# A change to a kernel

A Trainium2 kernel in raw Bass. Each change is traced through the code before it is run; then its result is given, and at the end why.

## The inputs

From the reference program:

~~~python
D_MODEL = 1024
BATCH = 1
SEQ = 256
DEPTH = 1
MIX_WIDTH = D_MODEL
CONV_CH = MIX_WIDTH // 2
RWKV_CH = MIX_WIDTH - CONV_CH
RWKV_HEAD = 64
RWKV_HEADS = RWKV_CH // RWKV_HEAD
CONV_WIDTH = 31
LORA_W = 64
LORA_A = 64
LORA_G = 128
RWKV_PROJ = 3 * RWKV_CH + LORA_W + LORA_A + LORA_G
IN_PROJ = 2 * CONV_CH + RWKV_PROJ
RWKV_SPLITS = [RWKV_CH, 2 * RWKV_CH, 3 * RWKV_CH, 3 * RWKV_CH + LORA_W, 3 * RWKV_CH + LORA_W + LORA_A]
PEER_HEADS = 8
PEER_NKEYS = 128
PEER_EXPERTS = PEER_NKEYS * PEER_NKEYS
PEER_DQ = 256
PEER_TOPK = 16
PEER_CHUNK = 128
RMS_EPS = 1e-6
LN_EPS = 1e-5
GN_EPS = 64e-5
F32 = jnp.float32
HEAD_DIM = 128
DSA_HEADS = 4
MOBA_HEADS = 4
IDX_HEADS = 8
IDX_DIM = 64
DSA_TOPK_MAX = 256
MOBA_BLOCK = 256
MOBA_TOPK = 3
D_FF = -(-8 * D_MODEL // 768) * 256
ROPE_THETA = 10000.0
EPS = 1e-6
NEG = -1e30
DSA_Q_BLOCK = 128
MOBA_Q_BLOCK = 32
DSA_W = DSA_HEADS * HEAD_DIM
MOBA_W = MOBA_HEADS * HEAD_DIM
IN_W = sum(IN_SIZES)
N_MOD = 6
def setup_inputs(seed=0):
    out = dict(first_inputs(seed))
    for name, value in second_inputs(seed + 1).items():
        if name != "x":
            out[name + "_2"] = value
    return out
def setup_inputs(seed=0):
    import zlib
    import numpy as np
    out = dict(_drawn_inputs(seed))
    spreads = {}
    factors = {'norm_mix_g': 4.509,
     'conv_dw_b': 5.268,
     'conv_ln_w': 6.759,
     'conv_ln_b': 6.914,
     'rwkv_w2': 2.905,
     'rwkv_a0': 4.147,
     'rwkv_k_k': 3.416,
     'rwkv_k_a': 3.591,
     'rwkv_gn_w': 7.424,
     'rwkv_gn_b': 7.369,
     'norm_ffn_g': 8.0,
     'g_mix_norm_2': 5.077,
     'g_ffn_norm_2': 4.07,
     'g_q_dsa_2': 8.0,
     'g_k_dsa_2': 8.0,
     'g_q_moba_2': 8.0,
     'g_k_moba_2': 8.0}
    for name, (base, spread) in spreads.items():
        noise = np.random.default_rng([zlib.crc32(name.encode()), seed]).standard_normal(out[name].shape)
        drawn = base * np.exp(spread * noise) if base else spread * noise
        out[name] = __import__('jax').numpy.asarray(drawn.astype(out[name].dtype))
    for name, factor in factors.items():
        out[name] = (out[name] * factor).astype(out[name].dtype)
    return out
~~~

## The kernel

This version passes the check below. Parts that the changes do not touch are left out, as marked.

~~~python
from contextlib import ExitStack
import numpy as np
import concourse.bass as bass
from concourse import mybir
ALU = mybir.AluOpType
ACT = mybir.ActivationFunctionType
F32 = mybir.dt.float32
U32 = mybir.dt.uint32
F32R = mybir.dt.float32r
AX_X = mybir.AxisListType.X
P = 128
D = 1024
KT = D // P
T = 256
# ... lines 15 to 31 left out
SLOT = KT * 512
GRING = 8
VECS = [("ada_b", 48), ("norm_mix_g", 8), ("conv_dw_b", CT), ("conv_ln_w", CT),
        ("conv_ln_b", CT), ("rwkv_mu", NPROJ), ("rwkv_w0", CT), ("rwkv_a0", CT), ("rwkv_k_k", CT),
        ("rwkv_k_a", CT), ("rwkv_r_k", CT), ("rwkv_gn_w", CT), ("rwkv_gn_b", CT), ("norm_ffn_g", 8),
        ("final_g", 8), ("c", 8), ("c_2", 8), ("b_mod_2", 48), ("g_mix_norm_2", 8), ("g_ffn_norm_2", 8),
# ... lines 38 to 57 left out
NSLOTS = _n
# ... lines 59 to 62 left out
KEYS_AT, ROPE_AT, EARLY_ROWS = NSLOTS, NSLOTS + 1, NSLOTS + 2
DECAY = float(np.exp(np.float64(-0.5)))
ORDER_IN = (12, 13, 4, 5, 6, 7, 0, 1, 2, 3, 8, 9, 10, 11)
def shape_constants():
    c = np.zeros((P, NCONST), np.float32)
# ... lines 68 to 70 left out
    r = np.arange(P)[:, None] % C
    q = np.arange(C)[None, :]
    same = r // 16 == q // 16
    put("ident", np.eye(P))
    put("ones", 1.0)
    put("bones", np.arange(P)[:, None] // C == np.arange(P)[None, :] // C)
# ... lines 77 to 81 left out
    put("oL", (q < r) & ~same)
    put("eye", r == q)
    put("chunk", np.arange(T)[None, :] % C != 0)
    put("iota", np.arange(TOPK)[None, :])
    rope = np.zeros((P, SLOT), np.float32)
    for n, dim in enumerate((HD, 64)):
        inv = 10000.0 ** (-np.arange(0, dim, 2, dtype=np.float32) / np.float32(dim))
# ... lines 89 to 102 stand in the diff
def build(nc, xT_in, vecs_in, consts_in, slots_in, experts_in, out):
    with ExitStack() as ctx:
        def sb(name, shape, dt=F32):
            return ctx.enter_context(nc.sbuf_tensor(name, shape, dt))
        def sem(name):
            return ctx.enter_context(nc.semaphore(name))
        psum = [ctx.enter_context(nc.psum_tensor(f"bank{i}", [P, 512], F32)) for i in range(8)]
        ring_at = -(-nc.sbuf_base // 32) * 32
        ring = sb("ring", [P, RING, SLOT])
        xT = sb("xT", [P, KT, T])
        uT = sb("uT", [P, KT, T])
        mixT = sb("mixT", [P, KT, T])
# ... lines 115 to 128 left out
        def area(at, *shape, rounded=False):
            n = int(np.prod(shape))
            assert at + n <= ARENA, (at, shape)
            a = arena[:, at:at + n]
            if rounded:
                a = nc.alloc_sbuf_tensor_at(f"rounded{at}", [P, n], F32R, offset=arena_at + 4 * at)[:, :]
            if len(shape) == 1:
                return a
            names = "abcde"[:len(shape)]
            kw = {k: s for k, s in zip(names[1:], shape[1:])}
            return a.rearrange(f"p ({' '.join(names)}) -> p {' '.join(names)}", **kw)
# ... lines 140 to 142 left out
        def vcol(name, j=0, n=1):
            return vec[:, VCOL[name] + j:VCOL[name] + j + n]
        ident, ones, bones = cst("ident"), cst("ones"), cst("bones")
        slot_loaded = [sem(f"slot_loaded{i}") for i in range(RING)]
        slot_used = [sem(f"slot_used{i}") for i in range(RING)]
# ... lines 148 to 153 left out
        def load_slots(eng, first, last):
            for n in range(first, min(last, NSLOTS)):
# ... lines 156 to 158 left out
                eng.dma_start(ring[:, n % RING, 0:w], slots_in[n][:, 0:w]).then_inc(slot_loaded[n % RING], 16)
        def after(name, part=None):
            o, w = SLOTS[name]
            return o + (w if part is None else part) + RING
# ... lines 163 to 171 left out
        seq_v, seq_a, seq_g = sem("seq_v"), sem("seq_a"), sem("seq_g")
        chains = {}
        def chain(key, eng, s):
            if key not in chains:
                chains[key] = Chain(eng, s)
            chains[key].eng = eng
            return chains[key]
        GV = [(0, [SLOTS["ada"][0] + j for j in range(4)]), (0, [SLOTS["ada_b"][0] + j for j in range(4)]),
              (0, [SLOTS["ada_b"][0] + 4 + j for j in range(4)]), (1, None)]
        MOD_BANK = (6, 6, 7, 7)
        gv_out, gv_col = sem("gv_out"), sem("gv_col")
        early_loaded, early_used = [sem(f"early_loaded{j}") for j in range(4)], sem("early_used")
# ... lines 184 to 187 left out
        def pe_mod(pe, g, first, last):
            which, slots = GV[g]
# ... lines 190 to 228 left out
        nm_sq, nm_ms, nm_rstd, nm_n, nm_shift, nm_part = (sem("nm_" + x) for x in ("sq", "ms", "rstd", "n", "shift", "part"))
# ... lines 230 to 233 left out
        dots_done, wide_ready, wide_mm, wide_out = sem("dots_done"), sem("wide_ready"), sem("wide_mm"), sem("wide_out")
# ... lines 235 to 255 left out
        def act_squares(act, ready):
            for k in range(KT):
                ready(k)
                act.activation(uT[:, k, :], xT[:, k, :], ACT.Square).then_inc(nm_sq, 1)
# ... lines 260 to 264 left out
        def dve_add_square(dve, k):
# ... lines 266 to 268 left out
            dve.tensor_tensor(uT[:, 0, :], uT[:, 0, :], uT[:, k, :], ALU.add).then_inc(nm_part, 1)
# ... lines 270 to 311 left out
        c_ready, c_zero, eps_ready = sem("c_ready"), sem("c_zero"), sem("eps_ready")
        vec_ready, con_ready, x_ready = sem("vec_ready"), sem("con_ready"), sem("x_ready")
# ... lines 314 to 317 left out
        def plain_pieces(pe, n, mm):
            wait_slot(pe, n)
            for k in range(KT):
                pe.wait_ge(nm_shift, shifted[0] + k + 1)
                for i in range(PLAIN):
                    ins = pe.matmul(psum[i][:, 0:T], slot(n)[:, k, i * P:(i + 1) * P], uT[:, k, :],
                                    start=(k == 0), stop=(k == KT - 1))
                    if k == KT - 1:
                        ins.then_inc(mm, 1)
        mix_norm = Norm(gain[:, 0, :], mod1[:, 0:8])
        norms[0] = 0
        with nc.Block() as block:
            @block.sync
            def _(sp):
                sp.dma_start(vec[:], vecs_in).then_inc(vec_ready, 16)
                load_slots(sp, 0, 1)
                sp.dma_start(con[:], consts_in).then_inc(con_ready, 16)
                sp.dma_start(xT[:], xT_in).then_inc(x_ready, 16)
                load_slots(sp, 1, after("ada"))
            @block.scalar
            def _(act):
                act.wait_ge(vec_ready, 16)
                act.wait_ge(c_zero, 1)
                act.activation(csil[:, 0, :, 0], vcol("c", 0, 8), ACT.Silu).then_inc(c_ready, 1)
                act.activation(csil[:, 1, :, 0], vcol("c_2", 0, 8), ACT.Silu).then_inc(c_ready, 1)
                act.wait_ge(eps_ready, 4)
                act.preload_act_table_set("natural_log_exp_and_others")
                act.wait_ge(x_ready, 16)
                act_squares(act, lambda k: None)
                mix_norm.act_rstd(act)
                act_mod(act, 0)
            @block.tensor
            def _(pe):
                pe.wait_ge(c_ready, 2)
                pe_mod(pe, 0, 0, 2)
                pe.wait_ge(con_ready, 16)
                pe_sum_squares(pe)
                pe_mod(pe, 0, 2, KT)
                pe_mod_cols(pe, 0)
            @block.vector
            def _(dve):
                v = chain("v", dve, seq_v)
                dve.memset(csil[:], 0.0).then_inc(c_zero, 1)
                for j, e in enumerate((RMS_EPS, LN_EPS, GN_EPS, 1.0)):
                    dve.memset(epsc[:, j:j + 1], e).then_inc(eps_ready, 1)
                dve.wait_ge(vec_ready, 16)
                v(dve_mod(dve, 0))
                v(dve.scalar_tensor_tensor(gain[:, 0, :], mod1[:, 8:16], 1.0, vcol("norm_mix_g", 0, 8), ALU.add, ALU.mult))
                dve.wait_ge(x_ready, 16)
                dve.wait_ge(con_ready, 16)
# ... lines 368 to 374 left out
        split_hi, split_lo, split_xhi, split_xlo = (sem("split_" + x) for x in ("hi", "lo", "xhi", "xlo"))
        class Split:
# ... lines 377 to 399 left out
            def part(self, i):
# ... lines 401 to 419 left out
            def act_hi(self, act, i):
                if i < len(self.pieces):
                    wait_slot(act, self.pieces[i][0])
                    if i >= self.buffers:
                        act.wait_ge(self.mm, self.pieces[i - self.buffers][3] + 1)
                    act.copy(self.part(i), self.weights(i)).then_inc(self.hi_made, 1)
# ... lines 426 to 440 left out
            def pe_products(self, pe, i, dst, first_x=0, wait_x=True, late=()):
                pe.wait_ge(self.lo_made, self.base + i + 1)
                hi, lo = self.part(i), self.weights(i, True)
                for k in range(self.kts):
                    if wait_x and k % 2 == 0:
                        pe.wait_ge(split_xlo, self.xbase + (first_x + k) // 2 + 1)
                    if k in late:
                        pe.wait_ge(ff_lo, late.index(k) + 1)
# ... lines 449 to 468 left out
        rw = {x: sem("rw_" + x) for x in ("xs", "th", "sg", "lora", "sigw", "a", "g", "L", "D", "sq", "ss", "nrm",
                                          "rk", "bonus", "gout", "ssmax")}
        in_mm, in_ev, in_zero, in_glu = sem("in_mm"), sem("in_ev"), sem("in_zero"), sem("in_glu")
        cv_loaded, cv_mm, cv_ev, cv_sum, cv_sub, cv_sq, cv_sd, cv_out = (
            sem(f"cv_{x}") for x in ("loaded", "mm", "ev", "sum", "sub", "sq", "sd", "out"))
# ... lines 474 to 477 left out
        with nc.Block() as block:
            @block.sync
            def _(sp):
                load_slots(sp, after("ada"), after("w_in_b"))
            @block.gpsimd
            def _(pool):
                pool.memset(pB[:, :, 0:1], 0.0).then_inc(in_zero, 1)
                pool.memset(ypad[:, :, 0:TAPS - 1], 0.0).then_inc(in_zero, 1)
                pool.memset(ypad[:, :, PAD - 2:PAD], 0.0).then_inc(in_zero, 1)
                pool.memset(dec[:, :, :, 0:1], 1.0).then_inc(in_zero, 1)
# ... lines 488 to 536 left out
            def _(act):
                mix_norm.act(act, win, rooted=True)
                for i in range(GLU_AT):
# ... lines 540 to 554 left out
                    elif i == 5:
                        for ct in range(CT):
                            act.wait_ge(rw["lora"], ct // 2 + 1)
                            half = slice((ct % 2) * T, (ct % 2 + 1) * T)
                            act.activation(T0[:, ct, :], psum[3 + ct // 2][:, half], ACT.Sigmoid,
                                           bias=vcol("rwkv_w0", ct)).then_inc(rw["sigw"], 1)
                            act.activation(T1[:, ct, :], psum[5 + ct // 2][:, half], ACT.Sigmoid,
                                           bias=vcol("rwkv_a0", ct)).then_inc(rw["a"], 1)
# ... lines 563 to 569 left out
                    elif i == 8:
                        act.wait_ge(in_zero, 4)
                        for sign in (-1, 1):
                            for ct in range(CT):
# ... lines 574 to 576 left out
                                act.activation(dec[:, ct, :, 1:] if sign < 0 else by_chunk(T3)[:, ct], by_chunk(T3)[:, ct],
                                               ACT.Exp, scale=sign * DECAY).then_inc(rw["D"], 1)
                    elif i == 10:
                        act.wait_ge(rw["ssmax"], 1)
                        act.activation(bv, bv, ACT.Ln).then_inc(rw["nrm"], 1)
                        act.wait_ge(rw["nrm"], 1)
                        act.activation(bv, bv, ACT.Exp, scale=-0.5).then_inc(rw["nrm"], 1)
                win.act_hi(act, NTILE - 1)
            @block.vector
            def _(dve):
# ... lines 587 to 606 left out
                for ct in range(CT):
                    dve.tensor_tensor_scan(T3[:, ct, :], cst("chunk"), T0[:, ct, :], 0.0, ALU.mult,
                                           ALU.add).then_inc(rw["L"], 1)
# ... lines 610 to 636 left out
                dve.wait_ge(rw["nrm"], 2)
# ... lines 638 to 664 left out
                v(dve.tensor_scalar(fgsq[:, 0:4], vcol("final_g", 0, 4), 1.0 / D, None, ALU.mult))
                v(dve.tensor_tensor(fgsq[:, 0:4], fgsq[:, 0:4], vcol("final_g", 0, 4), ALU.mult))
                v(dve.tensor_scalar(fgsq[:, 4:8], vcol("final_g", 4, 4), D ** -0.5, None, ALU.mult))
# ... lines 668 to 700 left out
        rc_mm, rc_ev, rc_copy, rc_y, rc_var, rc_sd = (sem(f"rc_{x}") for x in ("mm", "ev", "copy", "y", "var", "sd"))
        HEAD = (slice(0, 64), slice(64, 128))
        SBANKS = 5
# ... lines 704 to 728 left out
        def tiles4(bank, n=C):
            return bank[:, 0:CT * n].rearrange("p (c x) -> p c x", c=CT)
        with nc.Block() as block:
            @block.sync
            def _(sp):
                for b in range(4):
                    for a, at, first, last in TAP_AT[b]:
                        for s in range(4):
                            sp.dma_start(a[32 * s:32 * s + 32, at:at + WIDE * (last - first)].rearrange(
                                "p (c x) -> p c x", x=WIDE), ypad[32 * b:32 * b + 32, first:last, s:s + WIDE]
                                         ).then_inc(cv_loaded, 16)
                load_slots(sp, after("w_in_b"), after("ada_b"))
            @block.tensor
            def _(pe):
# ... lines 743 to 758 left out
                for k, c in ORDER:
# ... lines 760 to 766 left out
                    bank = psum[n % SBANKS]
# ... lines 768 to 886 left out
            def _(dve):
# ... lines 888 to 909 left out
                for k, c in ORDER:
                    if k not in BY_DVE:
                        continue
                    bank = made(dve, k, c)
# ... lines 914 to 948 left out
                    elif k in ("RN", "H1", "H2", "H3") and c >= 2:
                        part = ("RN", "H1", "H2", "H3").index(k)
# ... lines 951 to 979 left out
            def _(act):
# ... lines 981 to 985 left out
                def conv_out(ct):
# ... lines 987 to 989 left out
                    act.activation(mixT[:, ct, :], psum[6 + ct % 2][:, 0:T], ACT.Identity,
                                   bias=vcol("conv_dw_b", ct)).then_inc(cv_ev, 1)
                act.preload_act_table_set("natural_log_exp_and_others")
                for k, c in ORDER:
                    if k in BY_DVE:
                        continue
                    bank = made(act, k, c)
# ... lines 997 to 1010 left out
                    elif (k, c) == ("V1", 2):
                        act.wait_ge(cv_sub, 1)
                        act.activation(squares, mixT[:, 0:CT, :], ACT.Square).then_inc(cv_sq, 1)
# ... lines 1014 to 1028 left out
        keys_loaded = sem("keys_loaded")
        ff_lo = sem("ff_lo")
        def residual_split(tag, name, tiles, kts, rhs, at, width=512, **how):
            s0 = SLOTS[name][0]
            return Split([(s0 + s, width, col, i) for i, (s, col) in enumerate(tiles)], kts, rhs, at, sem(tag + "_mm"),
                         **how)
        def residual_block(tag, name, tiles, rhs, gates, load, at, width=512, kts=KT, buffers=6, x_split=None,
                           squares=True, early_rows=False, split=None, following=None, last_pair=False, last_parts=(), late_dots=False):
            ev = sem(tag + "_ev")
            s0 = SLOTS[name][0]
            sp3 = split or residual_split(tag, name, tiles, kts, rhs, at, width=width, buffers=buffers, x_split=x_split)
            mm = sp3.mm
            with nc.Block() as block:
                @block.sync
                def _(sp):
                    if early_rows:
                        for j in range(4):
                            sp.dma_start(early[:, j, :], slots_in[EARLY_ROWS + j]).then_inc(early_loaded[j], 16)
                        sp.wait_ge(split_xlo, sp3.xbase + KT // 2)
                        sp.dma_start(mixT[:, :, :].rearrange("p a t -> p (a t)"), slots_in[KEYS_AT][:, 0:2 * HEADS * NKEYS]
                                     ).then_inc(keys_loaded, 16)
                    load_slots(sp, *load)
                @block.tensor
                def _(pe):
                    for i in range(len(tiles)):
                        sp3.pe_products(pe, i, psum[i][:, 0:T], wait_x=squares,
                                        late=last_parts if i == 0 else ()).then_inc(mm, 1)
                    if squares:
                        pe_sum_rest(pe)
                @block.scalar
                def _(act):
# ... lines 1060 to 1076 left out
                    for i in range(len(tiles)):
# ... lines 1078 to 1080 left out
                        if squares:
                            act.wait_ge(ev, i + 1)
                            act.activation(uT[:, i, :], xT[:, i, :], ACT.Square).then_inc(nm_sq, 1)
                @block.vector
                def _(dve):
# ... lines 1086 to 1098 left out
                    for i, (s, _) in enumerate(tiles):
# ... lines 1100 to 1109 left out
                        dve.wait_ge(mm, i + 1)
                        dve.scalar_tensor_tensor(xT[:, i, :], psum[i][:, 0:T], gates[:, i:i + 1], xT[:, i, :],
                                                 ALU.mult, ALU.add).then_inc(ev, 1)
# ... lines 1113 to 1135 left out
        roots = mixT[:, 0:2, :]
# ... lines 1137 to 1152 left out
        wq_mm, wq_ev, wq_ev1, ut_mm, ut_ev = (sem(x) for x in ("wq_mm", "wq_ev", "wq_ev1", "ut_mm", "ut_ev"))
        mod2_read = sem("mod2_read")
        sc_mm, sc_used, tk_ready, tk_best, tk_exp, tk_expert = (
            sem(x) for x in ("sc_mm", "sc_used", "tk_ready", "tk_best", "tk_exp", "tk_expert"))
        row_loaded = [sem(f"row_loaded{j}") for j in range(GRING)]
        rows_used, dotted, gelued, diag_ready = (sem(x) for x in ("rows_used", "dotted", "gelued", "diag_ready"))
        px_ev, px_mm, px_out, px_sq, px_gsq, px_ms, px_var = (sem("px_" + x) for x in ("ev", "mm", "out", "sq", "gsq",
# ... lines 1160 to 1172 left out
        px_gsqa, px_ln = sem("px_gsqa"), sem("px_ln")
        GSQ_DVE = 4
        px_part = sem("px_part")
# ... lines 1176 to 1178 left out
        with nc.Block() as block:
            @block.sync
            def _(sp):
                load_slots(sp, after("w_out"), SLOTS["w_in2"][0])
                last = NROW - 1
                sp.wait_ge(row_loaded[last % GRING], 16 * (last // GRING + 1))
                load_slots(sp, SLOTS["w_in2"][0], after("w_q"))
            @block.gpsimd
            def _(pool):
                pool.wait_ge(early_used, 4)
                for h in range(HEADS):
                    for tt in range(TT):
                        pool.wait_ge(tk_expert, h + 2 if h else tt + 1)
                        for k in range(TOPK):
                            r = row_of(h, tt, k)
                            if r >= GRING:
                                pool.wait_ge(rows_used, r - GRING + 1)
                            at = h * TOPK + k
                            pool.indirect_dma_start(rows[:, r % GRING, :], None, experts_in,
                                                    bass.IndirectOffsetOnAxis(ap=expert[:, tt, at:at + 1], axis=0)
                                                    ).then_inc(row_loaded[r % GRING], 16)
# ... lines 1200 to 1296 left out
            def _(act):
# ... lines 1298 to 1332 left out
                for h in range(HEADS):
                    for tt in range(TT):
                        for k in range(TOPK):
# ... lines 1336 to 1345 left out
                            if h == HEADS - 1 and n == 18:
                                act.wait_ge(rows_used, TILE0_DONE)
                                for half in range(2):
                                    act.copy(ptok[:, 0, 512 * half:512 * half + 512], psum[half][:, :]).then_inc(px_ev, 1)
# ... lines 1350 to 1358 left out
                for tt in range(TT):
                    act.wait_ge(px_var, 2 * tt + 2)
                    act.activation(roots[:, :, half_tile(tt)], roots[:, :, half_tile(tt)], ACT.Ln).then_inc(px_ln, 1)
# ... lines 1362 to 1365 left out
            def _(dve):
# ... lines 1367 to 1386 left out
                def shape(ts):
# ... lines 1388 to 1440 left out
                def add_out(tt, first=0, last=KT):
                    for k in range(first, last):
                        dve.wait_ge(px_mm, 4 * tt + k // 2 + 1)
                        dve.scalar_tensor_tensor(xT[:, k, half_tile(tt)],
                                                 psum[4 + k // 2][:, (k % 2) * T + tt * P:(k % 2) * T + (tt + 1) * P],
                                                 mod1[:, 40 + k:41 + k], xT[:, k, half_tile(tt)],
                                                 ALU.mult, ALU.add).then_inc(px_out, 1)
                def gain_squares(tt, first=0, last=GSQ_DVE):
                    for k in range(first, last):
                        dve.wait_ge(px_out, KT * tt + k + 1)
                        dve.scalar_tensor_tensor(gsq[:, k, half_tile(tt)], xT[:, k, half_tile(tt)], fgsq[:, k:k + 1],
                                                 xT[:, k, half_tile(tt)], ALU.mult, ALU.mult).then_inc(px_gsq, 1)
                def first_partial(j):
# ... lines 1454 to 1457 left out
                    dve.tensor_reduce(partial[:, j, :], (gsq if j else uT)[:, :, half_tile(0)].rearrange("p k t -> p t k"),
                                      AX_X, ALU.add).then_inc(px_part, 1)
                def variances(tt):
                    dve.wait_ge(px_ms, tt + 1)
                    dve.tensor_scalar(roots[:, 0, half_tile(tt)], psum[0][:, half_tile(tt)], RMS_EPS, None,
                                      ALU.add).then_inc(px_var, 1)
                    dve.wait_ge(px_var, 2 * tt + 1)
                    dve.scalar_tensor_tensor(roots[:, 1, half_tile(tt)], roots[:, 0, half_tile(tt)], RMS_EPS,
                                             psum[1][:, half_tile(tt)], ALU.mult, ALU.add).then_inc(px_var, 1)
# ... lines 1467 to 1473 left out
                for tt in range(TT):
# ... lines 1475 to 1483 left out
                    for half in range(2):
                        decode(half, 0, ts)
                        decode(half, 1, ts)
# ... lines 1487 to 1492 left out
                for h in range(HEADS):
                    for tt in range(TT):
                        for k in range(TOPK):
                            r, n = row_of(h, tt, k), tt * TOPK + k
                            dve.wait_ge(row_loaded[r % GRING], 16 * (r // GRING + 1))
                            dve.tensor_tensor_reduce(rows[:, r % GRING, 0:D], rows[:, r % GRING, 0:D], utok[:, tt, :],
                                                     1.0, 0.0, ALU.mult, ALU.add, hdot[:, r:r + 1]).then_inc(dotted, 1)
# ... lines 1500 to 1517 left out
                            if h == 0 and n == 4:
                                dve.wait_ge(mod2_read, 1)
                                v(dve.scalar_tensor_tensor(gain[:, 2, :], mod2[:, 8:16], 1.0, vcol("g_mix_norm_2", 0, 8),
                                                           ALU.add, ALU.mult))
                                v(dve.tensor_tensor(gain[:, 2, :], gain[:, 2, :], vcol("final_g", 0, 8), ALU.mult))
# ... lines 1523 to 1549 left out
        mix2_norm = Norm(gain[:, 2, :], mod2[:, 0:8], roots[:, 1, :])
# ... lines 1551 to 1564 left out
        items += [item("weight", 4, tt, wi[:, tt, :], scale=IDX_SCALE) for tt in range(TT)]
        items += [item("feat", 5, i * P, qk[:, 8 + i, :]) for i in range(4)]
        items += [item("feat", 6, i * P, qk[:, 12 + i, :]) for i in range(4)]
        items += [item("token", 7, tt, vtok[:, 1, tt, :]) for tt in range(TT)]
        items += [item("feat", 8 + i // 4, (i % 4) * P, sgate[:, i, :], ACT.Sigmoid) for i in range(16)]
        i2_mm, i2_ev = sem("i2_mm"), sem("i2_ev")
        i2_feat = [n for n, it in enumerate(items) if it[0] == "feat"]
# ... lines 1572 to 1578 stand in the diff
            n, k = W2[s], slice(4 * half, 4 * half + 4)
            wait_slot(act, n)
            act.copy(whi[:, k, :], slot(n)[:, k, :]).then_inc(tok_hi, 1)
        def dve_token(dve, s, half):
            n, k = W2[s], slice(4 * half, 4 * half + 4)
            dve.wait_ge(tok_hi, 2 * TOKENS.index(s) + half + 1)
            dve.tensor_tensor(slot(n, rounded=True)[:, k, :], slot(n)[:, k, :], whi[:, k, :],
# ... lines 1586 to 1595 stand in the diff
        hr = {x: sem("hr_" + x) for x in ("mm", "sq", "ln", "rec", "nrm", "read", "fin")}
        ix_relu, ix_acc, ix_top = sem("ix_relu"), sem("ix_acc"), sem("ix_top")
        gains2 = ("g_q_dsa_2", "g_k_dsa_2", "g_q_moba_2", "g_k_moba_2")
        NITEM = len(items)
        LAST_OF = [1 + 2 * p if p < 4 else 10 + 2 * p for p in range(NPAIR)]
# ... lines 1601 to 1607 stand in the diff
                30: (13, 14), 31: (14, 15), 32: (15, 16), 33: (16, 17), 34: (17, 18), 35: (18, 19), 36: (19, 20)}
# ... lines 1609 to 1622 stand in the diff
                return qki[:, g:min(g + 2, 5), :]
            return qk[:, 2 * p:2 * p + 2, :]
# ... lines 1625 to 1632 stand in the diff
                    m = AUX[kind, j]
                    if m == 3:
                        pe.wait_ge(wide_out, 2)
                    if m >= 4:
# ... lines 1637 to 1644 stand in the diff
                def sums(p):
                    bank = aux_bank("sum", p)
# ... lines 1647 to 1662 stand in the diff
                    half = slice(64 * (h % 2), 64 * (h % 2) + 64)
                    bank = aux_bank("score", j)
                    pe.wait_ge(hr["fin"], TURNS.index(NPAIR + NQI - 1) + 1)
                    pe.matmul(bank[:, 0:width[tt]], qki[half, h // 2, tt * P:(tt + 1) * P], qki[half, 4, 0:width[tt]],
                              start=True, stop=True).then_inc(hr["mm"], 1)
                keep_busy(pe, 8)
                plain_pieces(pe, W2[0], i2_mm)
                pe.wait_ge(rope_loaded, 16)
                for n, (kind, s, col, *_) in enumerate(items):
# ... lines 1672 to 1675 left out
                    if n >= 4:
                        pe.wait_ge(i2_ev, n - 3)
                    bank, w = psum[n % 4], slot(W2[s])
                    cols = slice(col * P, (col + 1) * P)
                    if kind == "feat":
                        ins = wi2.pe_products(pe, i2_feat.index(n) - PLAIN, bank[:, 0:T])
                    elif kind == "weight":
                        for k in range(KT):
                            ins = pe.matmul(bank[:, 0:HEADS], uT[:, k, cols], w[:, k, P:P + HEADS],
                                            start=(k == 0), stop=(k == KT - 1))
                    else:
                        for k in range(KT):
                            if k % 4 == 0:
                                pe.wait_ge(tok_lo, 2 * TOKENS.index(s) + k // 4 + 1)
                            xh, xl = wi2.xh[:, k, cols], wi2.xl[:, k, cols]
                            pe.matmul(bank[:, :], xh, whi[:, k, :], start=(k == 0), stop=False)
                            pe.matmul(bank[:, :], xl, whi[:, k, :], start=False, stop=False)
                            ins = pe.matmul(bank[:, :], xh, slot(W2[s], rounded=True)[:, k, :], start=False,
                                            stop=(k == KT - 1))
# ... lines 1695 to 1702 stand in the diff
                    if n in (2, 3):
                        pe.wait_ge(wide_ready, n - 1)
                        if n == 3:
                            pe.wait_ge(wide_out, 1)
                        pe.matmul(psum[7][:, :], ones, wide[:, 512 * (n - 2):512 * (n - 1)], start=True,
                                  stop=True).then_inc(wide_mm, 1)
            @block.scalar
            def _(act):
                def squares(p):
                    act.wait_ge(i2_ev, LAST_OF[p] + 1)
                    if p >= 4:
                        act.wait_ge(hr["nrm"], 2 * p - 6)
                    act.activation(rs[:, p % 4], pair(p), ACT.Square).then_inc(hr["sq"], 1)
                def roots_of(p):
                    m = AUX["sum", p]
                    act.wait_ge(hr["mm"], m + 1)
                    act.activation(rs[:, p % 4], psum[4 + m % 4][:, :].rearrange("p (j t) -> p j t", j=2), ACT.Ln,
                                   bias=epsc[:, 0:1], scale=1.0 / HD).then_inc(hr["ln"], 1)
                    act.wait_ge(hr["ln"], p + 1)
                    act.activation(rs[:, p % 4], rs[:, p % 4], ACT.Exp, scale=-0.5).then_inc(hr["rec"], 1)
                def positive(j):
                    tt, m = j // HEADS, AUX["score", j]
                    act.wait_ge(hr["mm"], m + 1)
# ... lines 1726 to 1729 left out
                for n, (kind, s, col, dst, func, scale) in enumerate(items):
                    if n >= PLAIN and n + LEAD in i2_feat:
                        wi2.act_hi(act, i2_feat.index(n + LEAD) - PLAIN)
# ... lines 1733 to 1736 left out
                    act.activation(dst, psum[n % 4][:, 0:of], func, scale=scale).then_inc(i2_ev, 1)
                    if n in LAST_OF:
                        squares(LAST_OF.index(n))
# ... lines 1740 to 1746 left out
                    if n == 18:
                        act.copy(uT[:, 0:4, :], mixT[:, 4:8, :])
# ... lines 1749 to 1753 left out
            @block.vector
            def _(dve):
                v = chain("v", dve, seq_v)
                def normalize(p):
                    dve.wait_ge(hr["rec"], p + 1)
                    for j in range(2):
# ... lines 1760 to 1776 stand in the diff
                    dve.wait_ge(ix_relu, j + 1)
                    if h:
                        dve.wait_ge(ix_acc, j)
                    dst = score[:, tt, 0:width[tt]]
                    prev = causal[:, tt, 0:width[tt]] if h == 0 else dst
                    dve.scalar_tensor_tensor(dst, relu[:, j % 4, 0:width[tt]], wi[:, tt, h:h + 1], prev,
                                             ALU.mult, ALU.add).then_inc(ix_acc, 1)
                def top_round(r):
                    for op in range(2):
                        for tt in range(TT):
# ... lines 1787 to 1789 left out
                            else:
                                dve.wait_ge(ix_top, 4 * r + 2 * op + tt - 1)
                            if op == 0:
                                ins = dve.max(max8[:, tt, :], src[:, tt, 0:width[tt]])
                            else:
                                ins = dve.match_replace(left[:, tt, 0:width[tt]], max8[:, tt, :],
                                                        src[:, tt, 0:width[tt]], TAKEN)
# ... lines 1797 to 1804 stand in the diff
                                      csil[:, 1, 4 * half:4 * half + 4, 0].unsqueeze(2).to_broadcast([P, 4, P]),
                                      ALU.mult).then_inc(wide_ready, 1)
                dve.wait_ge(rope_loaded, 16)
                for n in range(NITEM):
                    if n in DOTS:
                        dve.wait_ge(wide_out, 2)
                        mod_dots(dve, *DOTS[n])
                    if n >= PLAIN and n + LEAD in i2_feat:
                        wi2.dve_lo(dve, i2_feat.index(n + LEAD) - PLAIN)
# ... lines 1814 to 1831 left out
                for tt in range(TT):
                    w = slice(0, width[tt])
                    v(dve.tensor_scalar(maskd[:, tt, w], left[:, tt, w], TAKEN / 2, NEG, ALU.is_gt, ALU.mult))
                    v(dve.tensor_tensor(maskd[:, tt, w], maskd[:, tt, w], causal[:, tt, w], ALU.add))
# ... lines 1836 to 1839 left out
        br_mm, br_ev, br_t = sem("br_mm"), sem("br_ev"), sem("br_t")
        wbr = Split([(SLOTS["w_br"][0] + n // 8, D, (n % 8) * P, n) for n in range(16)], 4, mixT, 19840, br_mm)
# ... lines 1842 to 1845 left out
        at = {x: sem("at_" + x) for x in ("s", "sm", "max", "exp", "rec", "p", "t", "pT", "o", "oT")}
# ... lines 1847 to 1849 left out
        with nc.Block() as block:
            @block.tensor
            def _(pe):
# ... lines 1853 to 1858 left out
                def flips(n):
                    b, h, tt, w = what(n)
                    pe.wait_ge(at["p"], n + 1)
                    if n >= 2:
                        pe.wait_ge(at["pT"], n - 1)
                    for st_ in range(tt + 1):
                        ins = pe.transpose(psum[4 + n % 2][:, st_ * P:(st_ + 1) * P],
                                           sm[:, n % 4, st_ * P:(st_ + 1) * P], ident)
                    ins.then_inc(at["t"], 1)
# ... lines 1868 to 1876 left out
                for n in range(NI + 3):
                    if n < NI:
                        scores(n)
                    if 2 <= n < NI + 2:
                        flips(n - 2)
# ... lines 1882 to 1884 left out
            def _(dve):
                for n in range(NI + 1):
                    if n < NI:
                        b, h, tt, w = what(n)
                        dve.wait_ge(at["s"], n + 1)
                        if n >= 4:
                            dve.wait_ge(at["t"], n - 3)
                        mask = (causal if b else maskd)[:, tt, 0:w]
                        dve.scalar_tensor_tensor(sm[:, n % 4, 0:w], psum[n % 3][:, 0:w], HD ** -0.5, mask,
                                                 ALU.mult, ALU.add).then_inc(at["sm"], 1)
                        dve.wait_ge(at["sm"], n + 1)
                        dve.tensor_reduce(nmax[:, n:n + 1], sm[:, n % 4, 0:w], AX_X, ALU.max,
                                          negate=True).then_inc(at["max"], 1)
                    if n:
                        m, w = n - 1, what(n - 1)[3]
                        dve.wait_ge(at["exp"], m + 1)
                        dve.reciprocal(rsm[:, m:m + 1], psm[:, m:m + 1]).then_inc(at["rec"], 1)
                        dve.wait_ge(at["rec"], m + 1)
                        dve.tensor_scalar(sm[:, m % 4, 0:w], sm[:, m % 4, 0:w], rsm[:, m:m + 1], None,
                                          ALU.mult).then_inc(at["p"], 1)
                wbr.dve_prime(dve)
            @block.scalar
            def _(act):
                for n in range(NI + 3):
                    if n < NI:
                        b, h, tt, w = what(n)
                        act.wait_ge(at["max"], n + 1)
                        act.activation(sm[:, n % 4, 0:w], sm[:, n % 4, 0:w], ACT.Exp, bias=nmax[:, n:n + 1],
                                       accum_out=psm[:, n:n + 1]).then_inc(at["exp"], 1)
                    if 2 <= n < NI + 2:
                        m, w = n - 2, what(n - 2)[3]
                        act.wait_ge(at["t"], m + 1)
                        if m >= 2:
                            act.wait_ge(at["o"], m - 1)
                        act.copy(pT[:, m % 2, 0:w], psum[4 + m % 2][:, 0:w]).then_inc(at["pT"], 1)
                    if n >= 3:
                        b, h, tt, w = what(n - 3)
                        act.wait_ge(at["o"], n - 2)
                        act.copy(mixT[:, 4 * b + h, tt * P:(tt + 1) * P], psum[6 + (n - 3) % 2][:, 0:P]).then_inc(at["oT"], 1)
                    if 13 <= n < 16:
                        wbr.act_prime(act, n - 13, n - 12)
        if STOP == "attn":
            return
        o2 = residual_split("o2", "w_out2", eight, KT, merged, 0, buffers=5, x_at=11552,
                            own=(sem("o2_hi"), sem("o2_lo")))
        with nc.Block() as block:
            @block.sync
            def _(sp):
                load_slots(sp, after("w_in2"), after("w_br"))
            @block.tensor
            def _(pe):
                for n in range(16):
                    if n >= 8:
                        pe.wait_ge(br_ev, n - 7)
                    wbr.pe_products(pe, n, psum[n % 8][:, 0:T], 4 * (n // 8)).then_inc(br_mm, 1)
            @block.scalar
            def _(act):
                wbr.act_x(act)
                for n in range(LEAD, 16):
                    wbr.act_hi(act, n)
                    if n in (5, 7, 9):
                        o2.act_prime(act, (n - 5) // 2, (n - 3) // 2)
                    if n == 11:
                        act.wait_ge(split_xlo, wbr.xbase + KT // 2)
                        act.copy(mixT[:, 4:8, :], uT[:, 0:4, :])
                for k in range(0, KT - 2, 2):
                    act.wait_ge(br_t, k + 2)
                    o2.act_x_pair(act, k)
            @block.vector
            def _(dve):
                s0 = SLOTS["w_br"][0]
                wbr.dve_x(dve)
                for n in range(16):
# ... lines 1958 to 1968 left out
                    if b:
                        dve.wait_ge(br_ev, n + 1)
                        dve.tensor_tensor(merged[:, m, :], merged[:, m, :], dst, ALU.add).then_inc(br_t, 1)
# ... lines 1972 to 1977 left out
        gu_mm, gu_act, gu_ev = sem("gu_mm"), sem("gu_act"), sem("gu_ev")
# ... lines 1979 to 1983 left out
        ff_hi = sem("ff_hi")
# ... lines 1985 to 1990 left out
        with nc.Block() as block:
            @block.sync
            def _(sp):
                load_slots(sp, after("mod_late"), after("w_gu"))
            @block.tensor
            def _(pe):
                keep_busy(pe, 8)
                pe.wait_ge(split_lo, wgu.base + LEAD)
                for k in range(KT):
                    pe.wait_ge(split_xlo, wgu.xbase + k + 1)
                    for n in range(LEAD):
                        hi, lo, dst = wgu.part(n), wgu.weights(n, True), psum[n][:, 0:T]
                        pe.matmul(dst, hi[:, k, :], wgu.xh[:, k, :], start=(k == 0), stop=False)
                        pe.matmul(dst, hi[:, k, :], wgu.xl[:, k, :], start=False, stop=False)
                        ins = pe.matmul(dst, lo[:, k, :], wgu.xh[:, k, :], start=False, stop=(k == KT - 1))
                        if k == KT - 1:
                            ins.then_inc(gu_mm, 1)
                for n in range(LEAD, 4 * NGU):
                    s, j = n // 4, n % 4
                    if s >= 2:
                        if j < 2:
                            pe.wait_ge(gu_act, 2 * (s - 2) + j + 1)
                        else:
                            pe.wait_ge(gu_ev, 2 * (s - 2) + j - 1)
                    wgu.pe_products(pe, n, psum[n % 8][:, 0:T], wait_x=False).then_inc(gu_mm, 1)
            @block.scalar
            def _(act):
                ffn2_norm.act_rstd(act)
                for k in range(KT):
                    act.wait_ge(nm_n, KT * ffn2_norm.n + k + 1)
                    act.activation(wgu.xh[:, k, :], uT[:, k, :], ACT.Identity,
                                   bias=ffn2_norm.shifts[:, k:k + 1]).then_inc(split_xhi, 1)
                for m in range(4 * NGU):
                    s, j = m // 4, m % 4
                    wgu.act_hi(act, m + LEAD)
                    if m == 4 * NGU - 3:
                        down.act_prime(act, 0, 1)
                    if j < 2:
                        act.wait_ge(gu_mm, m + 1)
                        act.activation(ff[:, 2 * s + j, :], psum[m % 8][:, 0:T], ACT.Silu).then_inc(gu_act, 1)
                    elif s:
                        n = 2 * (s - 1) + j - 2
                        act.wait_ge(gu_ev, n + 1)
                        act.copy(ffh[:, n, :], ff[:, n, :]).then_inc(ff_hi, 1)
            @block.vector
            def _(dve):
                def lower_part(k):
                    dve.wait_ge(split_xhi, wgu.xbase + k + 1)
                    dve.scalar_tensor_tensor(wgu.xl[:, k, :], uT[:, k, :], ffn2_norm.shifts[:, k:k + 1], wgu.xh[:, k, :],
                                             ALU.add, ALU.subtract).then_inc(split_xlo, 1)
# ... lines 2041 to 2071 left out
        out_done = sem("out_done")
        with nc.Block() as block:
            @block.sync
            def _(sp):
                sp.dma_start(out, xT[:]).then_inc(out_done, 16)
                sp.wait_ge(out_done, 16)
STOP = None
def kernel(**inputs):
# ... lines 2080 to 2127 left out
    consts, rope = shape_constants()
# ... lines 2129 to 2138 left out
    xT = np.ascontiguousarray(w["x"][0].T.reshape(KT, P, T).transpose(1, 0, 2))
# ... lines 2140 to 2148 left out
~~~

## The check

Each version is built for the chip and then run in the instruction-level simulator with its race detector on. The run must end, and the outputs must be finite and agree with the reference within bounds. A version can fail by a data race, a semaphore race, a deadlock, NaN or inf, wrong values, a read of memory that it has not written, or a refusal by the build. The simulator fills memory that was never written with NaN and refuses most reads of bytes that still belong to an earlier tile.

## Change 1, to the kernel above

~~~diff
--- before.py
+++ after.py
@@ -89,14 +89,8 @@
         ang = (np.arange(T, dtype=np.float32)[:, None] * inv[None, :].astype(np.float32)).T
         reps = P // (dim // 2)
         rope[:, n * 512:n * 512 + T] = np.tile(np.cos(ang), (reps, 1))
-        rope[:, n * 512 + T:n * 512 + 512] = np.tile(np.sin(ang), (reps, 1))
-        rot = np.zeros((P, P), np.float32)
-        for i in range(P):
-            if i % dim < dim // 2:
-                rot[i + dim // 2, i] = -1.0
-            else:
-                rot[i - dim // 2, i] = 1.0
-        rope[:, 1536 + n * P:1536 + (n + 1) * P] = rot
+        sign = np.where(np.arange(P) % dim < dim // 2, -1.0, 1.0).astype(np.float32)
+        rope[:, n * 512 + T:n * 512 + 512] = np.tile(np.sin(ang), (reps, 1)) * sign[:, None]
     t = np.arange(TT)[None, :, None] * P + np.arange(P)[:, None, None]
     rope[:, 1024:1536] = np.where(np.arange(T)[None, None, :] <= t, 0.0, NEG).reshape(P, 512)
     return c, rope
@@ -1572,7 +1566,7 @@
         wi2 = Split([(W2[items[n][1]], 512, items[n][2], n) for n in i2_feat[PLAIN:]], KT, uT, 11552, i2_mm,
                     buffers=4, x_at=17696)
         whi = area(21792, KT, CH, rounded=True)
-        rope, rope_loaded = area(25900, 1792), sem("rope_loaded")
+        rope, rope_loaded = area(25900, 1536), sem("rope_loaded")
         tok_hi, tok_lo = sem("tok_hi"), sem("tok_lo")
         TOKENS = (2, 7)
         def act_token(act, s, half):
@@ -1586,10 +1580,10 @@
                               ALU.subtract).then_inc(tok_lo, 1)
         cos, sin = (rope[:, 0:T], rope[:, 512:512 + T]), (rope[:, T:512], rope[:, 512 + T:1024])
         causal = rope[:, 1024:1536].rearrange("p (t s) -> p t s", t=TT)
-        rot = (rope[:, 1536:1664], rope[:, 1664:1792])
         NPAIR, NQI = 8, 3
         rs = area(15648, 4, 2, T)
-        turned = mixT[:, 2:4, :]
+        turned = (mixT[:, 2:4, :], mixT[:, 0:2, :])
+        swapped, roots_read = sem("swapped"), sem("roots_read")
         maskd, relu = area(15648, TT, T), area(16160, 4, T)
         score, left, max8 = area(21792, TT, T), area(22304, TT, T), area(22816, TT, 8)
         width = [P * (tt + 1) for tt in range(TT)]
@@ -1601,7 +1595,6 @@
         SUM_AFTER = {2: 0, 4: 1, 6: 2, 8: 3, 19: 4, 21: 5, 23: 6, 25: 7}
         ROOT_AFTER = {3: 0, 5: 1, 7: 2, 9: 3, 20: 4, 22: 5, 24: 6, 26: 7}
         NORM_AT = {5: 0, 7: 1, 9: 2, 11: 3, 21: 4, 23: 5, 25: 6, 27: 7}
-        FLIP_AFTER = {6: 0, 8: 1, 10: 2, 12: 3, 14: 8, 15: 9, 16: 10, 22: 4, 24: 5, 26: 6, 28: 7}
         TURN_AT = {8: 0, 9: 1, 11: 2, 13: 3, 16: 8, 17: 9, 19: 10, 24: 4, 26: 5, 27: 6, 29: 7}
         TURNS = [TURN_AT[t] for t in sorted(TURN_AT)]
         DOTS = {5: (0, 1), 6: (1, 2), 8: (2, 4), 12: (4, 6), 13: (6, 8), 22: (8, 10), 25: (10, 12), 29: (12, 13),
@@ -1609,14 +1602,13 @@
         FIRST_SCORE = 29
         AUX = {}
         for n in range(NITEM):
-            for key, table in (("sum", SUM_AFTER), ("flip", FLIP_AFTER)):
-                if n in table:
-                    AUX[key, table[n]] = len(AUX)
+            if n in SUM_AFTER:
+                AUX["sum", SUM_AFTER[n]] = len(AUX)
             if FIRST_SCORE <= n < FIRST_SCORE + HEADS:
                 for j in (2 * (n - FIRST_SCORE), 2 * (n - FIRST_SCORE) + 1):
                     AUX["score", j] = len(AUX)
         AUX_KEY = list(AUX)
-        assert TURNS == [x[1] for x in AUX_KEY if x[0] == "flip"]
+        HALVES = [2 if p < NPAIR else 4 for p in TURNS]
         def pair(p):
             if p >= NPAIR:
                 g = 2 * (p - NPAIR)
@@ -1625,8 +1617,23 @@
         with nc.Block() as block:
             @block.sync
             def _(sp):
-                sp.dma_start(rope, slots_in[ROPE_AT][:, 0:1792]).then_inc(rope_loaded, 16)
+                sp.dma_start(rope, slots_in[ROPE_AT][:, 0:1536]).then_inc(rope_loaded, 16)
                 load_slots(sp, after("w_q"), after("w_in2"))
+            @block.gpsimd
+            def _(pool):
+                for t, p in enumerate(TURNS):
+                    x, half = pair(p), P // HALVES[t]
+                    if t == 1:
+                        pool.wait_ge(roots_read, 1)
+                    if t >= 2:
+                        pool.wait_ge(hr["fin"], t - 1)
+                    if p < NPAIR:
+                        pool.wait_ge(hr["nrm"], 2 * p + 2)
+                    else:
+                        pool.wait_ge(i2_ev, 15)
+                    for part in range(HALVES[t]):
+                        a, b = half * part, half * (part + 1 - 2 * (part % 2))
+                        pool.dma_start(turned[t % 2][b:b + half, 0:x.shape[1], :], x[a:a + half]).then_inc(swapped, 16)
             @block.tensor
             def _(pe):
                 def aux_bank(kind, j):
@@ -1637,8 +1644,6 @@
                         old, i = AUX_KEY[m - 4]
                         if old == "sum":
                             pe.wait_ge(hr["ln"], i + 1)
-                        elif old == "flip":
-                            pe.wait_ge(hr["read"], TURNS.index(i) + 1)
                         else:
                             pe.wait_ge(ix_relu, i + 1)
                     return psum[4 + m % 4]
@@ -1647,16 +1652,6 @@
                     pe.wait_ge(hr["sq"], p + 1)
                     for j in range(2):
                         ins = pe.matmul(bank[:, j * T:(j + 1) * T], ones, rs[:, p % 4, j, :], start=True, stop=True)
-                    ins.then_inc(hr["mm"], 1)
-                def flips(p):
-                    bank = aux_bank("flip", p)
-                    if p < NPAIR:
-                        pe.wait_ge(hr["nrm"], 2 * p + 2)
-                    else:
-                        pe.wait_ge(i2_ev, 15)
-                    x = pair(p)
-                    for j in range(x.shape[1]):
-                        ins = pe.matmul(bank[:, j * T:(j + 1) * T], rot[p // NPAIR], x[:, j, :], start=True, stop=True)
                     ins.then_inc(hr["mm"], 1)
                 def index_scores(j):
                     tt, h = j // HEADS, j % HEADS
@@ -1695,8 +1690,6 @@
                     ins.then_inc(i2_mm, 1)
                     if n in SUM_AFTER:
                         sums(SUM_AFTER[n])
-                    if n in FLIP_AFTER:
-                        flips(FLIP_AFTER[n])
                     if FIRST_SCORE <= n < FIRST_SCORE + HEADS:
                         index_scores(2 * (n - FIRST_SCORE))
                         index_scores(2 * (n - FIRST_SCORE) + 1)
@@ -1760,17 +1753,16 @@
                         dve.scalar_tensor_tensor(qk[:, 2 * p + j, :], qk[:, 2 * p + j, :], vcol(gains2[p // 2]),
                                                  rs[:, p % 4, j, :], ALU.mult, ALU.mult).then_inc(hr["nrm"], 1)
                 def turn(p):
-                    m, x, which = AUX["flip", p], pair(p), p // NPAIR
+                    t, x, which = TURNS.index(p), pair(p), p // NPAIR
                     n = x.shape[1]
-                    size = [P, n, T]
-                    dve.wait_ge(hr["mm"], m + 1)
-                    dve.tensor_tensor(turned[:, 0:n, :], psum[4 + m % 4][:, 0:n * T].rearrange("p (j t) -> p j t", j=n),
-                                      sin[which].unsqueeze(1).to_broadcast(size), ALU.mult).then_inc(hr["read"], 1)
+                    size, other = [P, n, T], turned[t % 2][:, 0:n, :]
+                    dve.wait_ge(swapped, 16 * sum(HALVES[:t + 1]))
+                    dve.tensor_tensor(other, other, sin[which].unsqueeze(1).to_broadcast(size), ALU.mult).then_inc(hr["read"], 1)
                     if p < NPAIR:
                         dve.wait_ge(hr["nrm"], 2 * p + 2)
                     v(dve.tensor_tensor(x, x, cos[which].unsqueeze(1).to_broadcast(size), ALU.mult))
-                    dve.wait_ge(hr["read"], TURNS.index(p) + 1)
-                    dve.tensor_tensor(x, x, turned[:, 0:n, :], ALU.add).then_inc(hr["fin"], 1)
+                    dve.wait_ge(hr["read"], t + 1)
+                    dve.tensor_tensor(x, x, other, ALU.add).then_inc(hr["fin"], 1)
                     dve.wait_ge(hr["fin"], TURNS.index(p) + 1)
                 def accumulate(j):
                     tt, h = j // HEADS, j % HEADS
@@ -1797,8 +1789,9 @@
                             ins.then_inc(ix_top, 1)
                 mix2_norm.dve(dve, wi2, late=True)
                 for k in range(KT):
-                    dve.scalar_tensor_tensor(xT[:, k, :], xT[:, k, :], vcol("final_g", k), roots[:, 0, :],
-                                             ALU.mult, ALU.mult)
+                    ins = dve.scalar_tensor_tensor(xT[:, k, :], xT[:, k, :], vcol("final_g", k), roots[:, 0, :],
+                                                   ALU.mult, ALU.mult)
+                ins.then_inc(roots_read, 1)
                 for half in range(2):
                     dve.tensor_tensor(wide[:, 512 * half:512 * half + 512].rearrange("p (a b) -> p a b", a=4),
                                       ident.unsqueeze(1).to_broadcast([P, 4, P]),
~~~

### Trace

1. The hunks, in order.
- `shape_constants`: the two rotation matrices leave columns 1536:1792 of `rope`; a sign is multiplied into the sin columns.
- `rope` area: 1792 columns become 1536.
- `rot` is dropped. `turned` becomes two buffers, `mixT[:, 2:4, :]` and `mixT[:, 0:2, :]`. Semaphores `swapped` and `roots_read` are new.
- `FLIP_AFTER` goes; `AUX` holds only "sum" and "score", so bank numbers `m` shift. `HALVES` is new.
- The sync DMA of `rope` shrinks to 1536 columns; a gpsimd program issues partition-swapping DMAs.
- PE: `flips`, its calls and its `aux_bank` branch go.
- DVE: `turn(p)` reads the swapped copy instead of PSUM; `roots_read` is incremented on the last `final_g` product.

2. Arithmetic. The old product gave `out[i] = -x[i+dim/2]` for the lower half and `x[i-dim/2]` for the upper. New, `HALVES` 2: half is 64; part 0 has a=0, b=64·(0+1)=64; part 1 has a=64, b=64·(2-2)=0. With `HALVES` 4: half is 32; parts give (0→32), (32→0), (64→96), (96→64). Those are swaps inside each block of `dim`. `sign` is -1 where `p % dim < dim // 2`, and it multiplies the destination row's sin. The values match. For pair 10, `qki[:, 4:5]` has one column block, and `0:x.shape[1]` is 0:1 on both sides.

3. `rope` layout. Cos/sin use columns 0:1024 and `causal` 1024:1536. Nothing printed reads past 1536, and the DMA width equals the area. This closes.

4. PSUM banks. `AUX` now runs sum 0..3 as m=0..3 (n=2,4,6,8), sum 4..7 as m=4..7 (n=19,21,23,25), and the 16 scores as m=8..23. The wait `m == 3` → `wide_out >= 2` now guards sum 3 on bank 7, and its place at n=8 lies after the n=2 and n=3 products into `psum[7]`. At m=4 the old user is sum 0, so PE waits `hr["ln"] >= 1`; at m=8 it is sum 4, `ln >= 5`; at m=12 it is score 0, `ix_relu >= 1`. `hr["mm"]` counts one for each aux product, so `m + 1` stays right in `roots_of` and `positive`. The removed increments go with the removed flip waits. No bank fault here.

5. Can the new waits stop for ever? `TURNS` is 0,1,2,3,8,9,10,4,5,6,7. Pool at t=0 waits `nrm >= 2`, produced by `normalize(0)` at n=5, before `turn(0)` at n=8. At t=1 it waits `roots_read >= 1`, incremented before the DVE item loop. At t=2 it waits `fin >= 1`, from `turn(0)`. At t=4 (p=8) it waits `fin >= 3` and `i2_ev >= 15`; DVE turns 0, 1 and 2 are at n=8, 9 and 11, and pair 8 turns at n=16. At t=10 (p=7) it waits `fin >= 9` and `nrm >= 16`, with `normalize(7)` at n=27 and the turn at n=29. No printed cycle.

6. Buffer reuse. `turned[t % 2]` was last read by turn t-2, whose final add raises `fin` to t-1; pool waits `fin >= t - 1`. So t=2 writes buffer 0 only after turn 0 finished, and t=10 waits for 9. Buffer 1 at t=1 overlays `roots`: DVE's last read carries `roots_read`, and the product before it in the stream feeds on the same rows. Left-out lines of `Norm` may hold other readers of `roots[:, 1, :]`; they cannot be judged. Buffer 0 at t=0 has no reuse wait, and the printed block uses `mixT[:, 2:4]` for nothing else; the printed ACT copy at n=18 reads `mixT[:, 4:8]`.

7. Legality. `pool.dma_start` runs SBUF to SBUF, with slices starting at 0, 32, 64 or 96 partitions and matching shapes; no PSUM operand. The added DVE `tensor_tensor` multiplies `other` in place by a broadcast sin, with both in SBUF starting at partition 0. This closes.

8. Source side. DMA t reads `pair(p)` after `nrm >= 2p+2`, so both columns are normalised. `turn` overwrites `x` after `swapped`. That protection depends on `swapped` truly meaning that the DMAs of turn t have landed, which is the next question.

9. What does `swapped` count? Each DMA does `.then_inc(swapped, 16)`, all turns on one semaphore. Thresholds are `16 * sum(HALVES[:t + 1])`: 32, 64, 96, 128, 192, 256, 320, 352, and so on. Does anything stop turn t+1's DMAs from being in flight when DVE waits for turn t?

First trip: pool issues two DMAs at t=0 once `nrm >= 2` (n=5). For t=1 it waits only `roots_read >= 1` and `nrm >= 4`. `normalize(1)` is at n=7, and DVE reaches `turn(0)`, with its wait for 32, at n=8. So four DMAs can be outstanding, up to 64 in total, against a wait for 32. Pool never waits on `swapped`.

10. Does the queue order make 32 mean the first two? The Trainium skill's DMA page states that a DMA's 16 increments come from engines that finish independently, that DMAs through the same engine are not ordered in completion, and that two in-flight DMAs sharing one semaphore let the later one's early completions fill the earlier one's count; it asks for one semaphore per in-flight slot. For example, 16 from the first DMA, 10 from the second and 6 from t=1's first make 32 while part of t=0's second has not landed. Nothing printed excludes that.

11. Does a later turn restore the order? At t=2 pool waits `fin >= 1`, which follows `turn(0)`. Turn 1's DMAs may still be outstanding, and nothing makes turn 2 wait for them: its other wait is `nrm >= 6`, from `normalize(2)` at n=9, the item at which `turn(1)` also stands. Which comes first inside item 9 is in left-out lines. Middle trip: turns 4 and 5 (pairs 8 and 9) both wait `i2_ev >= 15`; t=5 waits `fin >= 4`, which is turn 3 at n=13, while turn 4's wait for 192 stands at n=16. So eight DMAs of 16 can stand against a wait that needs four. Last: t=10 waits `fin >= 9`, then `nrm >= 16` at n=27, and turn 9 (pair 6) is also at n=27. The overlap at turns 0/1 and 4/5 is structural.

12. How is this met? The same early wait would also let DVE read `other` before its rows landed and overwrite `x` under a DMA read, so a data race hangs on the same cause. In ordinary simulated timing t=0's DMAs have items 6 and 7 in which to land, so values may well come out right; the ordering fault remains whatever the timing. By contrast `row_loaded` and `slot_loaded` keep one semaphore per slot.

13. Weighing. Arithmetic, banks, buffers and progress close on printed lines. The fault is `swapped`: a wait for 32 or 192 that increments of the following turn can meet. A check of semaphore ordering should report it first; the resulting data race on `turned` ranks second, and a pass remains possible if the detector takes one queue's DMAs as completing in order. The forecast is a semaphore race.

Verdict before the run: it fails with a semaphore race (chance of passing: 17 in 100).

### Result

The version failed with a semaphore race.

~~~text
SemaphoreRace: DVE (I-10376) waits for semaphore $215 swapped >= 32, which can be met by Pool (I-8624) (incremented it to 16), Pool (I-8625) (incremented it to 32) and also by Pool (I-8628) (incremented it to 48), Pool (I-8629) (incremented it to 64): on hardware the wait may pass after either.
~~~

## Trying a fix

Steps 9 to 11 found it: increments 48 and 64 come from turn 1's two Pool DMAs, which DVE's wait for 32 does not count. A repair must order each turn's increments after the earlier ones; one Pool wait does so without another semaphore.

~~~diff
--- before.py
+++ after.py
@@ -1624,4 +1624,6 @@
                 for t, p in enumerate(TURNS):
                     x, half = pair(p), P // HALVES[t]
+                    if t:
+                        pool.wait_ge(swapped, 16 * sum(HALVES[:t]))
                     if t == 1:
                         pool.wait_ge(roots_read, 1)
~~~

Before turn t issues, every earlier increment of swapped has arrived, so turn t's increments are ordered after those that any earlier DVE wait counts. Both buffers stay. The new wait needs only DMAs already issued, so it adds no cycle. The remaining risk is a fault that the first message hid, likely a left-out reader of roots or of mixT[:, 2:4, :]. Printed lines show none, so a pass is the likelier outcome. Chance of passing: 79 in 100.

The patched version passed the check.

The pass confirms that Pool's wait for all earlier turns closes the race that the simulator reported; the patched version was not run on a chip. It cures the fault with more order than needed: copies of adjacent turns no longer overlap in flight, though both buffers stay. The try's sentence that a repair must order each turn's increments after the earlier ones is too strict: one semaphore per buffer would also do, because Pool's wait on `hr["fin"]` already puts turn t+2's copies after turn t's wait. The forecast's worry about left-out readers of `roots` or `mixT[:, 2:4, :]` was a guess, and the run shows no such fault.

## Why change 1 failed

The rule that decides it is the one that step 10 takes from the Trainium skill's DMA page: when a wait does not count all of them, increments of DMAs in flight together on one semaphore do not tell which copy has landed.

Before the change the swapped rows came from PE through `hr["mm"]`, raised once per auxiliary product. Matmuls complete in program order, so `m + 1` there named one product.

A chip could be harmed too: the DMA page says engines finish independently, so DVE could read unlanded rows of `turned` or overwrite `x` under a copy (not run).

The trace in hindsight. The forecast was right, by the right cause. Steps 9 and 10 decided it. Step 8 is false in part: "DMA t reads `pair(p)` after `nrm >= 2p+2`, so both columns are normalised" holds for pairs 0 to 7; pairs 8, 9 and 10 wait `i2_ev` 15 instead. Step 9's thresholds recount correctly. The result settles step 13's doubt: the detector does not take these DMAs as completing in order. Step 6 on `Norm` and step 11 on the order inside item 9 rested on left-out lines; the pass of the patched version covers step 6 in the simulator alone.

To carry over. When several DMAs raise one semaphore, check whether one that a wait does not count can be issued both before that wait has passed and before the counted increments have arrived. If so, give each buffer its own semaphore and its own count, and issue a buffer's next copies only after the wait for its last ones, or make the issuing engine wait for the earlier copies' full count first.
